# A change to a kernel

A Trainium2 kernel in raw Bass. Each change is traced through the code before it is run; then its result is given, and at the end why.

## The inputs

From the reference program:

~~~python
D_MODEL = 1024
BATCH = 1
SEQ = 256
DEPTH = 2
N_HEADS = 16
HEAD_DIM = D_MODEL // N_HEADS
N_MIXERS = 2
DILATED_GROUPS = ((128, 1), (512, 4), (2048, 16))
N_DIL_GROUPS = len(DILATED_GROUPS)
N_KV_HEADS = 4
Q_PER_KV = N_HEADS // N_KV_HEADS
Q_BLOCK = 128
GRID_W = 64
ROPE_THETA = 10000.0
D_FF = (7 * D_MODEL) // 2
N_EXPERTS = 8
TOP_K = 2
N_MOD = 6
EPS = 1e-6
NEG_INF = -1e30
kernel_name = 'hybrid_dilated_axial_moe_encoder'
_drawn_inputs = setup_inputs
def setup_inputs(seed: int = 0) -> dict:
    key = jax.random.key(seed)
    ks = jax.random.split(key, 18)
    f32 = jnp.float32
    D = D_MODEL
    def nrm(k, shape, fan_in):
        return jax.random.normal(k, shape, f32) * (fan_in ** -0.5)
    return {
        'x': jax.random.normal(ks[0], (BATCH, SEQ, D), f32),
        'c': jax.random.normal(ks[1], (BATCH, D), f32),
        'mod_w': nrm(ks[2], (DEPTH, D, N_MOD * D), D),
        'mod_b': 0.02 * jax.random.normal(ks[3], (DEPTH, N_MOD * D), f32),
        'norm_g': 1.0 + 0.02 * jax.random.normal(ks[4], (DEPTH, 4, D), f32),
        'l0_w_in': nrm(ks[5], (D, N_DIL_GROUPS * 3 * D), D),
        'l0_w_out': nrm(ks[6], (D, D), D),
        'l0_ffn_w_gate': nrm(ks[7], (D, D_FF), D),
        'l0_ffn_w_up': nrm(ks[8], (D, D_FF), D),
        'l0_ffn_w_down': nrm(ks[9], (D_FF, D), D_FF),
        'l1_w_in': nrm(ks[10], (D, D + 2 * N_KV_HEADS * HEAD_DIM), D),
        'l1_q_norm_g': 1.0 + 0.02 * jax.random.normal(ks[11], (HEAD_DIM,), f32),
        'l1_k_norm_g': 1.0 + 0.02 * jax.random.normal(ks[12], (HEAD_DIM,), f32),
        'l1_w_out': nrm(ks[13], (D, D), D),
        'l1_router_w': nrm(ks[14], (D, N_EXPERTS), D),
        'l1_exp_w_gate': nrm(ks[15], (N_EXPERTS, D, D_FF), D),
        'l1_exp_w_up': nrm(ks[16], (N_EXPERTS, D, D_FF), D),
        'l1_exp_w_down': nrm(ks[17], (N_EXPERTS, D_FF, D), D_FF),
    }
def setup_inputs(seed=0):
    import zlib
    import numpy as np
    out = dict(_drawn_inputs(seed))
    spreads = {}
    factors = {'l1_q_norm_g': 3.654, 'l1_k_norm_g': 3.653}
    for name, (base, spread) in spreads.items():
        noise = np.random.default_rng([zlib.crc32(name.encode()), seed]).standard_normal(out[name].shape)
        drawn = base * np.exp(spread * noise) if base else spread * noise
        out[name] = __import__('jax').numpy.asarray(drawn.astype(out[name].dtype))
    for name, factor in factors.items():
        out[name] = (out[name] * factor).astype(out[name].dtype)
    return out
~~~

## The kernel

This version passes the check below. Parts that the changes do not touch are left out, as marked.

~~~python
from contextlib import ExitStack
import numpy as np
import concourse.bass as bass
from concourse import mybir
F32 = mybir.dt.float32
F32R = mybir.dt.float32r
BF16 = mybir.dt.bfloat16
I32 = mybir.dt.int32
ALU = mybir.AluOpType
ACT = mybir.ActivationFunctionType
AX = mybir.AxisListType.X
DGE_RING = 3072
# ... lines 13 to 18 left out
P = 128
D = 1024
T = 256
NT = T // P
KC = D // P
NH = 16
DH = D // NH
NKV = 4
# ... lines 27 to 29 left out
FF = 3584
NE = 8
NEXTRA = 6
HP = P // 2
# ... lines 34 to 36 left out
BANK = 512
RAW = 6
SPL = 3
MRAW = 4
TILE = 2048
# ... lines 42 to 44 left out
M_FFN = M_WO0 + 4
NHALF = FF // 256
M_IN1 = M_FFN + 3 * NHALF
# ... lines 48 to 51 left out
NF = FF // 512
PASSES = ("S", "L", "S", "S", "S", "S", "M", "M")
# ... lines 54 to 58 left out
def has_a(kind):
    return kind in "ML"
def has_b(kind):
    return kind in "SL"
def steps_a(q):
    return NF * sum(has_a(kind) for kind in (PASSES + ("M",))[:q])
WIDE = 1
def sequence():
    steps = [(0, i) for i in range(NF)]
    wide = 0
# ... lines 69 to 76 left out
def steps_b(q, i):
    return sum(has_b(PASSES[u]) for u, _ in SEQ[:SEQ.index((q, i))])
# ... lines 79 to 104 left out
    for tt in range(NT):
# ... lines 106 to 122 left out
def build(nc, dram, out):
    ctx = ExitStack()
    with ctx:
        def sb(name, shape, dt=F32):
            return ctx.enter_context(nc.sbuf_tensor(name, shape, dt))
        def sem(name):
            return ctx.enter_context(nc.semaphore(name))
        raw = [sb(f"raw{i}", [P, TILE]) for i in range(RAW)]
        whi = [sb(f"whi{i}", [P, TILE], F32R) for i in range(SPL)]
        wlo = [sb(f"wlo{i}", [P, TILE], F32R) for i in range(SPL)]
# ... lines 133 to 137 left out
        ahi = sb("ahi", [P, KC, T], F32R)
        alo = sb("alo", [P, KC, T], F32R)
# ... lines 140 to 143 left out
        ccol = sb("ccol", [P, KC])
        mcol = sb("mcol", [P, 12, KC])
        acol = sb("acol", [P, 4, KC])
        gcol = sb("gcol", [P, 4, KC])
# ... lines 148 to 154 left out
        ht = arena[:, 0:KC * T].rearrange("p (k t) -> p k t", k=KC)
# ... lines 156 to 164 left out
        QT1 = arena[:, 6144:8192].rearrange("p (j t) -> p j t", j=KC)
# ... lines 166 to 173 left out
        hhi = sb("hhi", [P, BANK], F32R)
        hlo = sb("hlo", [P, BANK], F32R)
# ... lines 176 to 183 left out
        hhb = sb("hhb", [P, 4, P], F32R)
        xgb = arena[:, 12544:13056].rearrange("p (k t) -> p k t", k=KC)
# ... lines 186 to 189 left out
        xg = arena[:, 7168:8192].rearrange("p (k t) -> p k t", k=KC)
# ... lines 191 to 194 left out
        rw = sb("rw", [P, KC, NE])
# ... lines 196 to 221 left out
        ps = ctx.enter_context(nc.psum_tensor("ps", [P, 8 * BANK], F32))
        def bank(b, a=0, z=BANK):
            return ps[:, b * BANK + a:b * BANK + z]
        vectors = sem("vectors")
        setup = sem("setup")
        dist_landed = sem("dist_landed")
        zeroed = sem("zeroed")
# ... lines 229 to 234 stand in the diff
        colsum = sem("colsum")
        mcol_done = sem("mcol_done")
        turned = sem("turned")
        cols = sem("cols")
        c_act = sem("c_act")
        sq_done = sem("sq_done")
# ... lines 241 to 274 left out
        hlo_done = sem("hlo_done")
# ... lines 276 to 291 left out
        scat = sem("scat")
        y_add = sem("y_add")
        gb_copied = sem("gb_copied")
        ub_copied = sem("ub_copied")
# ... lines 296 to 312 left out
        def norm_of(k, post):
            at = ((k // 2) * 4 + (k % 2) * 2 + post) * KC
            return vcol[:, at:at + KC]
        def waits(eng, s, value):
            if not isinstance(value, int) or value > 0:
                eng.wait_ge(s, value)
        @block.sync
        def _(sp):
            def fetch(s, rr, src, dims):
                waits(sp, lo_done, s - RAW + 1 + 6 * rr)
# ... lines 323 to 354 left out
            def down(h, s, rr):
                fetch(s, rr, rows_of(dram["l0_ffn_w_down"], h * 256), (2, D))
            gate_up(0, M_FFN, 0)
            with sp.Fori(0, (NHALF - 2) // 2) as i:
# ... lines 359 to 361 left out
            gate_up(NHALF - 1, M_FFN + 3 * NHALF - 4, 0)
            down(NHALF - 2, M_FFN + 3 * NHALF - 2, 0)
            down(NHALF - 1, M_FFN + 3 * NHALF - 1, 0)
            for k in range(N_IN1):
                fetch(M_IN1 + k, 0, columns(dram["l1_w_in"], 256 * k), (KC, 256))
            for k in range(4):
                fetch(M_WO1 + k, 0, rows_of(dram["l1_w_out"], 256 * k), (2, D))
# ... lines 369 to 371 left out
            def e_down(e, i, s, rr):
                waits(sp, lo_done, s + 1 - RAW + 1 + 6 * rr)
# ... lines 374 to 383 left out
            def e_down_static(e, i, s):
                for k in range(2):
                    fetch(s + k, 0, dram["l1_exp_w_down"][bass.ds(e, 1), i * 512 + 256 * k:i * 512 + 256 * k + 256, :]
                          .rearrange("a (k p) c -> p (a k) c", p=P), (2, D))
            def expert_tiles(q, e, following, rr=0):
                for i in range(1, NF):
# ... lines 390 to 395 left out
                if following is None:
                    e_down(e, NF - 1, s, rr)
                else:
                    e_gate(following, 0, s, rr)
                    e_up(following, 0, s + 2, rr)
                    e_down(e, NF - 1, s + 4, rr)
                    e_gate(following, 1, s + 6, rr)
            chosen = [0]
            for n, (q, i) in enumerate(SEQ):
                if (q, i) == (WIDE, 0):
# ... lines 406 to 417 left out
            with sp.Fori(0, loops) as p:
                e = sp.value_load(ids[0:1, bass.ds(p + FIRST_M, 1)], min_val=0, max_val=NE - 1)
                following = sp.value_load(ids[0:1, bass.ds(p + FIRST_M + 1, 1)], min_val=0, max_val=NE - 1)
                expert_tiles(FIRST_M, e, following, NF * p)
            e = sp.value_load(ids[0:1, bass.ds(loops + FIRST_M, 1)], min_val=0, max_val=NE - 1)
            expert_tiles(FIRST_M, e, None, NF * loops)
# ... lines 424 to 431 left out
        def _(pool):
            def fetch_vector(layer, v):
                for kc in range(KC):
                    waits(pool, mod_used, 48 * layer + 8 * v + kc - MRAW + 1)
                    src = dram["mod_w"][layer, kc * P:(kc + 1) * P, bass.ds(v * D, D)]
                    pool.dma_start(mraw[kc % MRAW][:, :], src).then_inc(mod_landed[kc % MRAW], 16)
            fetch_vector(0, 0)
            with pool.Fori(1, 6) as v:
                fetch_vector(0, v)
            with pool.Fori(0, 6) as v:
                fetch_vector(1, v)
        @block.scalar
# ... lines 444 to 450 stand in the diff
                for tt in range(NT):
                    if wait_for:
                        act.wait_ge(*wait_for[tt])
                    act.activation(xo[:, tt, :], srcs[tt], ACT.Square,
                                   accum_out=ss[:, c, tt:tt + 1]).then_inc(sq_done, 1)
                act.wait_ge(rs_done, 2 * c + 1)
                act.activation(rstd[:, c, :], rms[:, c, :], ACT.Sqrt).then_inc(sqrt_done, 1)
            def modulated(k, split=True):
                act.wait_ge(acol_done, k + 1)
                for q in range(2):
                    act.wait_ge(xT_done, 4 * k + q + 1)
                    for j in range(2):
                        kc = 2 * q + j
                        ins = act.activation(ht[:, kc, :], bank(4 + q % 2, j * T, j * T + T), ACT.Identity,
                                             bias=shift_of(k)[:, kc:kc + 1], scale=acol[:, k, kc:kc + 1])
                    ins.then_inc(ht_done, 1)
                if split:
                    for q in range(4):
# ... lines 469 to 472 left out
                        act.activation(ahi[:, 2 * q:2 * q + 2, :], ht[:, 2 * q:2 * q + 2, :],
                                       ACT.Copy).then_inc(ahi_done, 1)
            def gate_row(k):
                act.wait_ge(gbp_done, k + 1)
                act.activation(gb[:, :], ps[:, 4 * BANK:6 * BANK], ACT.Copy).then_inc(gb_done, 1)
# ... lines 478 to 489 left out
            for s in range(SPL):
                high(s)
            modulated(0)
            with act.Fori(0, 2) as half:
                for k in range(N_QKV_HALF):
                    g, n, c = k // 6, k // 2 % 3, k % 2
                    act.wait_ge(w_used, k + 1 + N_QKV_HALF * half)
# ... lines 497 to 505 left out
                    high(k + SPL, 3 * half)
                for t in range(12):
# ... lines 508 to 514 left out
                    if 2 <= t <= 9:
                        u = t - 2
                        act.wait_ge(pt_done, 8 * half + u + 1)
                        act.activation(PT[:, u % 2, :, :].rearrange("p r k -> p (r k)"), ps[:, 4 * BANK:6 * BANK],
                                       ACT.Copy).then_inc(pte_a, 1)
                    if t >= 5 and t % 2:
                        jp = (t - 5) // 2
                        act.wait_ge(pv_done, 8 * half + 2 * jp + 2)
                        act.activation(oT[:, bass.ds(half * 4 + jp, 1), :].rearrange("p a t -> p (a t)"),
                                       bank(6 + jp % 2, 0, T), ACT.Copy).then_inc(o_done, 1)
            def mixer_out(at, m, sub, pairs):
                for q in range(4):
                    act.wait_ge(o_done, pairs - 6 + 2 * q)
                    act.activation(ahi[:, 2 * q:2 * q + 2, :], oT[:, 2 * q:2 * q + 2, :],
                                   ACT.Copy).then_inc(ahi_done, 1)
                for j in range(3):
                    high(m + j + SPL)
                gate_row(sub)
                squares_out(1 + 4 * (sub // 2), sub, m + 4)
                high(m + 3 + SPL)
            def squares_out(c, sub, used):
                squares(c, [ps[:, 2 * tt * BANK:2 * (tt + 1) * BANK] for tt in range(NT)],
                        [(first_out, sub + 1), (w_used, used)])
# ... lines 538 to 542 left out
            def silu(f, used):
                act.wait_ge(w_used, used)
                waits(act, h_ready, f)
                act.activation(sgl, bank(4), ACT.Silu).then_inc(silu_done, 1)
            def hidden_high(f):
                act.wait_ge(t_done, f + 1 - NHALF)
                act.activation(hhi[:, :], bank(6), ACT.Copy).then_inc(hhi_done, 1)
            def dense_high(f, used):
                act.wait_ge(h_ready, f + 1)
                act.wait_ge(w_used, used)
                act.activation(hhi[:, :], hsb, ACT.Copy).then_inc(hhi_done, 1)
# ... lines 554 to 572 left out
            for k in range(N_IN1):
                act.wait_ge(w_used, M_IN1 + k + 1)
# ... lines 575 to 592 left out
            for t in range(20):
# ... lines 594 to 601 left out
                if t >= 5 and t % 2:
                    i = (t - 5) // 2
                    act.wait_ge(pv_done, 16 + 2 * i + 2)
                    act.activation(oT[:, i, :], bank(6 + i % 2, 0, T), ACT.Copy).then_inc(o_done, 1)
# ... lines 606 to 610 left out
            def evacuate_gather(dst, hi, n, b, unit, earlier):
                act.wait_ge(gath, unit)
                waits(act, glo_done, earlier)
                for kc in range(KC):
                    ins = act.activation(dst[:, kc, :], ps[:, b * BANK + kc * n:b * BANK + (kc + 1) * n], ACT.Identity,
# ... lines 616 to 618 left out
                if hi is not None:
                    act.activation(hi, dst, ACT.Copy).then_inc(ghi_done, 1)
            def tail_of(q):
                return (alo if q == WIDE else ahi)[:, :, P:P + HP]
            def evacuate_gathers(q, b, p=0):
                unit = gathers(q) + p
                if has_a(PASSES[q]):
                    unit = unit + 1
                    same = q == FIRST_M + 1
                    evacuate_gather(xg, None if same else ahi[:, :, 0:P], P, b, unit, unit - 1)
                if has_b(PASSES[q]):
                    both = has_a(PASSES[q])
                    evacuate_gather(xgb, tail_of(q), HP, b + 2 * both, unit + 1, unit - both)
            def step(q, i, before, rr=0, tiles=6, aside=None, early=None, left=None):
                s, kind = tile_of(q, i), PASSES[q]
                high(s + SPL, rr)
                if left is not None:
                    act.wait_ge(w_used, s)
                    act.activation(ye, ps[:, 0:2 * BANK], ACT.Copy).then_inc(ye_done, 1)
                if before is not None and has_b(PASSES[before[0]]):
                    n = steps_b(*before) + 1
                    act.wait_ge(tb_done, n)
                    act.activation(sb_s, bank(7, 0, 4 * HP), ACT.Silu).then_inc(sb_silu, 1)
                    act.wait_ge(hb_done, n)
                    act.activation(hhb[:, :, 0:HP], sb_h, ACT.Copy).then_inc(bhi_done, 1)
                if has_a(kind):
                    silu(NHALF + steps_a(q) + i + rr, s + 2 + 6 * rr)
                high(s + 1 + SPL, rr)
                if has_b(kind):
                    act.wait_ge(w_used, s + 2)
                    act.activation(sb_g, bank(2), ACT.Copy).then_inc(gb_copied, 1)
                if early:
                    early()
                if before is not None and has_a(PASSES[before[0]]):
                    hidden_high(NHALF + steps_a(before[0]) + before[1] + rr)
                high(s + 2 + SPL, rr)
                if has_b(kind):
                    act.wait_ge(w_used, s + 4)
                    act.activation(sb_u, bank(3), ACT.Copy).then_inc(ub_copied, 1)
                if aside:
                    aside()
                for j in range(3, tiles):
                    high(s + j + SPL, rr)
            def high_again(p, s, rr):
                act.wait_ge(w_used, s + 4 + 6 * rr)
                act.activation(ahi[:, :, 0:P], xg, ACT.Copy).then_inc(ghi_done, 1)
            def expert_pass(q, p=0, final=False):
                rr = NF * p
# ... lines 667 to 670 left out
                for i in range(1, NF):
                    step(q, i, (q, i - 1), rr, 5 if final and i == NF - 1 else 6, aside.get(i))
                if final:
                    hidden_high(NHALF + steps_a(q) + NF - 1 + rr)
                    gate_row(3)
                    act.wait_ge(w_used, tile_of(q + 1, 0) + 2 + 6 * rr)
                else:
                    step(q + 1, 0, (q, NF - 1), rr)
                    act.wait_ge(w_used, tile_of(q + 1, 1) + 6 * rr)
                act.activation(ye, ps[:, 0:2 * BANK], ACT.Copy).then_inc(ye_done, 1)
            evacuate_gathers(0, 4)
            act.activation(warm[:, :], ones[:, 0:1], ACT.Silu)
            for n, (q, i) in enumerate(SEQ):
                aside, early = None, None
                if i == 5 and q == 0:
                    aside = lambda: evacuate_gathers(WIDE, 4)
                elif i % 2 == 0 and q == WIDE:
                    early = lambda: evacuate_gathers(WIDE + 1 + i // 2, 6)
                elif i == 5 and q == FIRST_M - 1:
                    aside = lambda: evacuate_gathers(FIRST_M, 4)
                left = SEQ[n - 2] if n >= 2 and SEQ[n - 2][1] == NF - 1 and SEQ[n - 2][0] != WIDE else None
                step(q, i, SEQ[n - 1] if n else None, 0, 6 if n else 4, aside, early, left)
            act.wait_ge(w_used, tile_of(FIRST_M, 1))
            act.activation(ye, ps[:, 0:2 * BANK], ACT.Copy).then_inc(ye_done, 1)
            act.wait_ge(routed, 2)
            loops = act.value_load(ids[0:1, LOOPS:LOOPS + 1], min_val=1, max_val=NEXTRA + 1)
            with act.Fori(0, loops) as p:
                expert_pass(FIRST_M, p)
            expert_pass(FIRST_M, loops, True)
            act.wait_ge(y_add, 1 + 4 * (FIRST_M + loops))
            squares(7, [yacc[:, tt, :] for tt in range(NT)])
        @block.tensor
# ... lines 703 to 712 stand in the diff
                return whi[s % SPL][:, a:z], wlo[s % SPL][:, a:z]
            def tokens_by_columns(b, s, rr=0, stage=None):
                ready(s, rr)
                for tt in range(NT):
                    for kc in range(KC):
# ... lines 718 to 724 stand in the diff
                for c in range(2):
                    for kc in range(KC):
# ... lines 727 to 733 stand in the diff
                for q in range(4):
                    if q >= 2:
                        pe.wait_ge(ht_done, 2 * k + q - 1)
                        if after:
                            after(q - 2)
                    for j in range(2):
# ... lines 740 to 744 left out
            def column_sums(V, b=7):
                pe.wait_ge(mod_used, 8 * V + 8)
                waits(pe, mcol_done, V)
                for kc in range(KC):
                    ins = pe.matmul(bank(b, kc, kc + 1), acc[:, kc * P:(kc + 1) * P], ones[:, 0:1], start=True, stop=True)
                ins.then_inc(colsum, 1)
            def spread_gate(sub):
                pe.wait_ge(dg_done, sub + 1)
                for kc in range(KC):
                    ins = pe.matmul(ps[:, 4 * BANK + kc * P:4 * BANK + (kc + 1) * P], ones, dg[:, kc * P:(kc + 1) * P],
                                    start=True, stop=True)
                ins.then_inc(gbp_done, 1)
            def idle_products(b, events, n=4):
                for s, value in events:
                    pe.wait_ge(s, value)
                    for _ in range(n):
                        pe.matmul(bank(b), zb[:, :], zb[:, :].unsqueeze(1).broadcast_to([P, BANK // P, P]),
                                  start=True, stop=True, skip_group_check=True)
# ... lines 763 to 774 left out
            with pe.Fori(0, 2) as half:
# ... lines 776 to 784 left out
                def scores(v):
# ... lines 786 to 791 left out
                    for g, keys, at in ((0, slice(0, T), 0), (1, own, T), (2, own, T + P)):
# ... lines 793 to 798 left out
                for t in range(11):
# ... lines 800 to 812 left out
                    if t >= 3:
# ... lines 814 to 819 left out
                        for c, (kt, g) in enumerate(((0, 0), (1, 0), (tt, 1), (tt, 2))):
                            for r in range(2):
                                j = 2 * jp + r
                                ins = pe.matmul(ps[64 * r:64 * r + DH, (6 + jp % 2) * BANK + tt * P:
                                                   (6 + jp % 2) * BANK + tt * P + P],
# ... lines 825 to 827 left out
            def mixer_out(k, m, sub):
                for j in range(4):
                    pe.wait_ge(alo_done, 4 * k + j + 1)
                    ready(m + j)
                    if j == 3:
                        spread_gate(sub)
                    for tt in range(NT):
                        for n in range(2):
                            for kk in range(2):
# ... lines 837 to 843 stand in the diff
            mixer_out(1, M_WO0, 0)
            through_boundary(0)
            transpose_stream(1, lambda: pe.wait_ge(xn_done, 4))
            def open_banks(n):
                for b in range(n):
                    pe.matmul(bank(b), zb[:, :], zb[:, :].unsqueeze(1).broadcast_to([P, BANK // P, P]), start=True, stop=False, skip_group_check=True)
            def hidden_T(f):
                pe.wait_ge(h_ready, f + 1)
# ... lines 852 to 868 stand in the diff
                pe.wait_ge(silu_done, f)
# ... lines 870 to 876 stand in the diff
            idle_products(6, ((htv_done, 3),))
            pe.wait_ge(htv_done, 4)
            columns_by_tokens(4, M_FFN, 0, 2)
            columns_by_tokens(5, M_FFN + 1)
            with pe.Fori(0, (NHALF - 2) // 4) as i:
                for k in range(4):
                    dense_step(4 * i + k + 1, M_FFN + 2 + 3 * k, 2 * i, V_FFN + 2 * i + k // 2 if k % 2 else None)
# ... lines 884 to 890 stand in the diff
            for k in range(N_IN1):
                if k >= 2:
                    pe.wait_ge(in1_evac, k - 1)
                tokens_by_columns(k % 2, M_IN1 + k, 0, 3 if k == 0 else None)
            idle_products(6, [(rope, ROPE_END - n) for n in (9, 7, 5, 3, 1)], 3)
# ... lines 896 to 905 left out
            def scores(u):
# ... lines 907 to 911 left out
                for r in range(2):
                    ins = pe.matmul(bank(2 * (u % 2) + r, 0, T), QT1[64 * r:64 * r + 64, i, tt * P:tt * P + P],
# ... lines 914 to 916 left out
            for t in range(19):
# ... lines 918 to 927 left out
                if t >= 3:
# ... lines 929 to 932 left out
                    for r in range(2):
                        for tk in range(NT):
                            at = D + NKV * DH + i // 2 * DH
                            ins = pe.matmul(ps[64 * r:64 * r + DH, (6 + i % 2) * BANK + tt * P:
                                               (6 + i % 2) * BANK + tt * P + P],
# ... lines 938 to 942 left out
            def logits_part(q):
                for kc in (2 * q, 2 * q + 1):
                    for tt in range(NT):
                        ins = pe.matmul(bank(6 + tt, 0, NE), ht[:, kc, tt * P:tt * P + P], rw[:, kc, :],
                                        start=(kc == 0), stop=(kc == KC - 1))
# ... lines 948 to 956 left out
            for at, first, second in ((0, ones, ones), (NE, upper, None), (2 * NE, ones, upper)):
                pe.matmul(bank(5, at, at + NE), first, mask[0], start=True, stop=second is None)
# ... lines 959 to 961 left out
            def gather_block(sel, n, b):
                for kc in range(KC):
                    for tt in range(NT):
                        ins = pe.matmul(ps[:, b * BANK + kc * n:b * BANK + (kc + 1) * n], xo[:, tt, kc * P:(kc + 1) * P],
                                        sel[:, tt, :], start=(tt == 0), stop=(tt == 1))
                ins.then_inc(gath, 1)
            def gather(q, b, p=0):
                pe.wait_ge(sel_done, q + 1 + p)
                if has_a(PASSES[q]):
                    gather_block(Sel, P, b)
                    b += 2
                if has_b(PASSES[q]):
# ... lines 974 to 999 stand in the diff
                for at, half in ((0, sb_g), (4 * HP, sb_u)):
                    for fc in range(4):
                        ins = pe.matmul(bank(7, at + fc * HP, at + fc * HP + HP), half[:, fc * P:fc * P + P], fold,
                                        start=True, stop=True)
                ins.then_inc(tb_done, 1)
            def downs(q, i, s, rr, after=None):
                wide = q == WIDE
                if has_a(PASSES[q]):
# ... lines 1008 to 1035 stand in the diff
                from_q = [(SgT, ye)]
                if q == FIRST_M - 1:
                    from_q += [(SgTl[:, 0:2 * P], yea), (SgTl[:, 2 * P:4 * P], yeb)]
                if tt:
                    pe.wait_ge(y_add, 4 * (q - 2 + p) + 3)
                for n in range(2):
                    for k, (gates, y) in enumerate(from_q):
                        ins = pe.matmul(bank(b + n), gates[:, tt * P:tt * P + P], y[:, n * BANK:n * BANK + BANK],
                                        start=k == 0, stop=k == len(from_q) - 1)
                    ins.then_inc(scat, 1)
            def turn_gates(q, b, p=0):
                pe.wait_ge(sg_done, q + 1 + p)
                at = 0
                for here, gates in ((has_a(PASSES[q]), Sg), (has_b(PASSES[q]), Sgb)):
# ... lines 1050 to 1053 left out
            def step(q, i, before, p=0, middle=None, n=0):
                s, kind, rr = tile_of(q, i), PASSES[q], NF * p
                fold_before = None
                if before is not None and has_b(PASSES[before[0]]):
                    pe.wait_ge(gb_copied, steps_b(*before) + 1)
                    fold_before = lambda: folded_T(steps_b(*before) + 1)
                if i == 0:
                    pe.wait_ge(glo_done, gathers(q + 1) + p)
                if has_a(kind):
# ... lines 1063 to 1070 stand in the diff
                if middle:
                    waits(pe, yb_add, added)
                    middle()
                waits(pe, yb_add, added - 2)
                expert_tiles(q, 5, 3, s + 2, rr)
                if before is None:
                    return
                if before[1] == 0 and before[0] != WIDE:
                    waits(pe, ye_done, before[0] - 1 + p)
                downs(before[0], before[1], s + 4, rr, (q, i))
            def gather_next(q, p=0):
                if q == 0:
                    pe.wait_ge(selT_e, 1)
                else:
                    pe.wait_ge(y_add, 4 * (q - 1 + p) + 1)
                gather(q + 1, 2 if PASSES[q] == "M" else 4, p)
            def gather_after(i):
                pe.wait_ge(selT_e, WIDE + 1 + i // 2 if i else 1)
                gather(WIDE + 1 + i // 2, 6)
            def middle_of(q, i, p=0, final=False):
                if q == 0:
                    return {4: lambda: turn_gates(0, 6), 5: lambda: gather_next(0)}.get(i)
                if q == WIDE:
                    return (lambda: gather_after(i)) if i % 2 == 0 else None
                if (q, i) == (WIDE + 1, 1):
                    return lambda: turn_gates(WIDE, 6)
                if i in (2, 3):
                    return lambda: scatter(q, i - 2, 2 if PASSES[q] == "M" else 4, p)
                if PASSES[q] == "M":
# ... lines 1100 to 1105 left out
            def expert_pass(q, p=0, final=False):
                for i in range(1, NF):
                    step(q, i, (q, i - 1), p, middle_of(q, i, p, final))
                if final:
                    hidden_T(NHALF + steps_a(q) + NF - 1 + NF * p)
                    spread_gate(3)
                    downs(q, NF - 1, tile_of(q + 1, 0), NF * p)
                else:
                    step(q + 1, 0, (q, NF - 1), p)
# ... lines 1115 to 1125 left out
            pe.wait_ge(y_add, 4 * (FIRST_M - 1 + loops) + 1)
# ... lines 1127 to 1129 left out
        def _(dve):
            def low(s, rr=0):
                dve.wait_ge(hi_done, s + 1 + 6 * rr)
                waits(dve, w_used, s - SPL + 1 + 6 * rr)
                dve.tensor_tensor(wlo[s % SPL][:, :], raw[s % RAW][:, :], whi[s % SPL][:, :].bitcast(F32),
                                  ALU.subtract).then_inc(lo_done, 1)
            def mod_tile(V, kc):
                dve.wait_ge(mod_landed[kc % MRAW], 16 * (2 * V + kc // MRAW + 1))
                src, c = mraw[kc % MRAW][:, :], ccol[:, kc:kc + 1]
                if kc == 0:
                    waits(dve, colsum, V)
# ... lines 1141 to 1144 left out
            def mod_store(V, b=7):
                dve.wait_ge(colsum, V + 1)
                dve.tensor_tensor(mcol[:, bass.ds(V, 1), :].rearrange("p a k -> p (a k)"), bank(b, 0, KC),
                                  bcol[:, bass.ds(V * KC, KC)], ALU.add).then_inc(mcol_done, 1)
            def root(c):
                dve.wait_ge(sq_done, 2 * (c + 1))
                dve.tensor_scalar(rms[:, c, :], ss[:, c, :], 1.0 / D, EPS, ALU.mult, ALU.add).then_inc(rs_done, 1)
# ... lines 1152 to 1172 left out
            def low_stationary(k):
                for q in range(4):
                    dve.wait_ge(ahi_done, 4 * k + q + 1)
                    dve.tensor_tensor(alo[:, 2 * q:2 * q + 2, :], ht[:, 2 * q:2 * q + 2, :],
                                      ahi[:, 2 * q:2 * q + 2, :].bitcast(F32), ALU.subtract).then_inc(alo_done, 1)
# ... lines 1178 to 1248 left out
            def mixer_out(k, m, c, sub):
                for q in range(4):
                    dve.wait_ge(ahi_done, 4 * k + q + 1)
                    dve.tensor_tensor(alo[:, 2 * q:2 * q + 2, :], oT[:, 2 * q:2 * q + 2, :],
                                      ahi[:, 2 * q:2 * q + 2, :].bitcast(F32), ALU.subtract).then_inc(alo_done, 1)
# ... lines 1254 to 1265 left out
            def hidden(f, used):
                dve.wait_ge(silu_done, f + 1)
                dve.wait_ge(w_used, used)
                dve.tensor_tensor(hsb, sgl, bank(5), ALU.mult).then_inc(h_ready, 1)
            def hidden_low(f, src):
                dve.wait_ge(hhi_done, f + 1)
                dve.tensor_tensor(hlo[:, :], src, hhi[:, :].bitcast(F32), ALU.subtract).then_inc(hlo_done, 1)
            def dense_step(f, s, rr, V=None, between=()):
# ... lines 1274 to 1277 left out
                dve.wait_ge(hlo_done, f)
# ... lines 1279 to 1317 left out
            for k in range(N_IN1):
# ... lines 1319 to 1325 left out
                if k < 5:
# ... lines 1327 to 1337 left out
                    if n == 0:
                        dst = t1[:, :, k * 256:k * 256 + 256].rearrange("p t (h d) -> p t h d", d=DH)
                        chain(dve.tensor_tensor(dst, qk, t2[:, 1], ALU.add))
                    else:
                        dst = t1[:, :, D:D + 2 * NKV * DH].rearrange("p t (h c d) -> p t h c d", h=NKV, c=2)
# ... lines 1343 to 1346 left out
            for t in range(19):
                if t < 16:
# ... lines 1349 to 1351 left out
                    dve.tensor_reduce(nm[:, 2 * u:2 * u + 2], src[:, :, 0:T], AX, ALU.max, negate=True).then_inc(nm_done, 1)
# ... lines 1353 to 1409 left out
            dve.tensor_tensor(fold, ident[:, 0:HP], ident[:, HP:P], ALU.add).then_inc(fold_done, 1)
# ... lines 1411 to 1488 left out
            def add_scattered(q, tt, b, p=0):
                u = q - 2 + p
                dve.wait_ge(y_add, 1 + 4 * u + 2 * tt)
                for n in range(2):
                    dve.wait_ge(scat, 4 * u + 2 * tt + n + 1)
                    part_y = yacc[:, tt, n * BANK:n * BANK + BANK]
                    dve.tensor_tensor(part_y, part_y, bank(b + n), ALU.add).then_inc(y_add, 1)
            def gathered_low(q, p=0):
                unit = gathers(q) + p
                if has_a(PASSES[q]):
                    unit = unit + 1
                    dve.wait_ge(ghi_done, unit)
                    dve.tensor_tensor(alo[:, :, 0:P], xg, ahi[:, :, 0:P].bitcast(F32), ALU.subtract).then_inc(glo_done, 1)
# ... lines 1502 to 1550 left out
            def turned_gates(q, p=0):
# ... lines 1552 to 1554 left out
                else:
                    dve.tensor_copy(SgT, bank(7 if PASSES[q] == "M" else 6, 0, NT * P)).then_inc(selT_e, 1)
            def step(q, i, before, p=0, tiles=6, aside=None, post=None):
                s, kind, rr = tile_of(q, i), PASSES[q], NF * p
                if before is not None and has_b(PASSES[before[0]]):
                    n = steps_b(*before) + 1
                    dve.wait_ge(sb_silu, n)
                    waits(dve, blo_done, n - 1)
# ... lines 1563 to 1579 left out
                for j in range(3, tiles):
                    if j == 5 and before is not None and before[0] == WIDE:
                        dve.wait_ge(w_used, s + 6)
# ... lines 1583 to 1625 left out
            dve.memset(yacc, 0.0).then_inc(y_add, 1)
# ... lines 1627 to 1652 left out
~~~

## The check

Each version is built for the chip and then run in the instruction-level simulator with its race detector on. The run must end, and the outputs must be finite and agree with the reference within bounds. A version can fail by a data race, a semaphore race, a deadlock, NaN or inf, wrong values, a read of memory that it has not written, or a refusal by the build. The simulator fills memory that was never written with NaN and refuses most reads of bytes that still belong to an earlier tile.

## Change 1, to the kernel above

~~~diff
--- before.py
+++ after.py
@@ -229,6 +229,7 @@
         landed = [sem(f"landed{i}") for i in range(RAW)]
         hi_done = sem("hi_done")
         lo_done = sem("lo_done")
+        hi_used = sem("hi_used")
         w_used = sem("w_used")
         mod_landed = [sem(f"mod_landed{i}") for i in range(MRAW)]
         mod_used = sem("mod_used")
@@ -444,7 +445,8 @@
         def _(act):
             def high(s, rr=0):
                 act.wait_ge(landed[s % RAW], 16 * (s // RAW + 1) + 16 * rr)
-                waits(act, w_used, s - SPL + 1 + 6 * rr)
+                waits(act, hi_used, s - SPL + 1 + 6 * rr)
+                waits(act, lo_done, s - SPL + 1 + 6 * rr)
                 act.activation(whi[s % SPL][:, :], raw[s % RAW][:, :], ACT.Copy).then_inc(hi_done, 1)
             def squares(c, srcs, wait_for=None):
                 act.activation(warm[:, :], ones[:, 0:1], ACT.Sqrt)
@@ -703,10 +705,15 @@
         def _(pe):
             def ready(s, rr=0):
                 pe.wait_ge(lo_done, s + 1 + 6 * rr)
-            def products(dst, stat, mov, start, stop):
+            def products(dst, stat, mov, start, stop, last=False, weights_still=False):
                 pe.matmul(dst, stat[0], mov[0], start=start, stop=False, skip_group_check=True)
-                pe.matmul(dst, stat[0], mov[1], start=False, stop=False, skip_group_check=True)
-                return pe.matmul(dst, stat[1], mov[0], start=False, stop=stop, skip_group_check=True)
+                cross = ((stat[1], mov[0]), (stat[0], mov[1]))
+                if weights_still:
+                    cross = cross[::-1]
+                hi = pe.matmul(dst, *cross[0], start=False, stop=False, skip_group_check=True)
+                if last:
+                    hi.then_inc(hi_used, 1)
+                return pe.matmul(dst, *cross[1], start=False, stop=stop, skip_group_check=True)
             def act_T(kc, a, z):
                 return ahi[:, kc, a:z], alo[:, kc, a:z]
             def weights(s, a, z):
@@ -718,7 +725,8 @@
                         if stage is not None and tt == 0 and kc % 2 == 0:
                             pe.wait_ge(alo_done, 4 * stage + kc // 2 + 1)
                         ins = products(bank(b, tt * 256, tt * 256 + 256), act_T(kc, tt * P, tt * P + P),
-                                       weights(s, kc * 256, kc * 256 + 256), kc == 0, kc == KC - 1)
+                                       weights(s, kc * 256, kc * 256 + 256), kc == 0, kc == KC - 1,
+                                       tt == NT - 1 and kc == KC - 1)
                 ins.then_inc(w_used, 1)
             def columns_by_tokens(b, s, rr=0, stage=None):
                 ready(s, rr)
@@ -727,7 +735,7 @@
                         if stage is not None and c == 0 and kc % 2 == 0:
                             pe.wait_ge(alo_done, 4 * stage + kc // 2 + 1)
                         ins = products(bank(b, c * T, c * T + T), weights(s, kc * 256 + c * P, kc * 256 + c * P + P),
-                                       act_T(kc, 0, T), kc == 0, kc == KC - 1)
+                                       act_T(kc, 0, T), kc == 0, kc == KC - 1, c == 1 and kc == KC - 1, True)
                 ins.then_inc(w_used, 1)
             def transpose_stream(k, src_ready, after=None):
                 src_ready()
@@ -837,7 +845,7 @@
                                 kc = 2 * j + kk
                                 ins = products(bank(2 * tt + n), act_T(kc, tt * P, tt * P + P),
                                                weights(m + j, kk * D + n * BANK, kk * D + n * BANK + BANK),
-                                               kc == 0, kc == KC - 1)
+                                               kc == 0, kc == KC - 1, tt == NT - 1 and n == 1 and kk == 1)
                         if j == 3 and tt == 0:
                             ins.then_inc(first_out, 1)
                     ins.then_inc(w_used, 1)
@@ -852,17 +860,17 @@
                 for fc in range(4):
                     ins = pe.transpose(bank(6, fc * P, fc * P + P), hsb[:, fc * P:fc * P + P], ident)
                 ins.then_inc(t_done, 1)
-            def down_tile(f, s, rr, fc0, dense, last=False):
-                if fc0 == 0:
-                    pe.wait_ge(hlo_done, f + 1)
+            def down_tile(f, s, rr, last=False):
+                pe.wait_ge(hlo_done, f + 1)
                 ready(s, rr)
-                for tt in range(NT if dense else 1):
+                for tt in range(NT):
                     for n in range(2):
                         for k in range(2):
-                            fc = (2 * k + tt) if dense else fc0 + k
+                            fc = 2 * k + tt
                             ins = products(bank(2 * tt + n), (hhi[:, fc * P:fc * P + P], hlo[:, fc * P:fc * P + P]),
-                                           weights(s, k * D + n * BANK, k * D + n * BANK + BANK), False, last and k == 1)
-                    if dense and last and tt == 0:
+                                           weights(s, k * D + n * BANK, k * D + n * BANK + BANK), False, last and k == 1,
+                                           tt == NT - 1 and n == 1 and k == 1)
+                    if last and tt == 0:
                         ins.then_inc(first_out, 1)
                 ins.then_inc(w_used, 1)
             def dense_step(f, s, rr, V=None):
@@ -870,7 +878,7 @@
                 columns_by_tokens(4, s, rr)
                 pe.wait_ge(h_ready, f)
                 columns_by_tokens(5, s + 1, rr)
-                down_tile(f - 1, s + 2, rr, 0, True)
+                down_tile(f - 1, s + 2, rr)
                 if V is not None:
                     column_sums(V)
             open_banks(4)
@@ -884,7 +892,7 @@
             dense_step(NHALF - 1, M_FFN + 3 * NHALF - 4, 0)
             pe.wait_ge(h_ready, NHALF)
             spread_gate(1)
-            down_tile(NHALF - 1, M_IN1 - 1, 0, 0, True, last=True)
+            down_tile(NHALF - 1, M_IN1 - 1, 0, last=True)
             through_boundary(1)
             transpose_stream(2, lambda: pe.wait_ge(xn_done, 6))
             idle_products(6, ((htv_done, 5), (htv_done, 6)))
@@ -974,26 +982,32 @@
                     gather_block(Selb, HP, b)
             def tail_of(q):
                 return (alo if q == WIDE else ahi)[:, :, P:2 * P]
-            def half_products(b, stat, hi, lo, start, stop):
-                pe.matmul(bank(b), stat, hi, start=start, stop=False, skip_group_check=True)
-                return pe.matmul(ps[0:HP, b * BANK:(b + 1) * BANK], stat[:, 0:HP], lo, start=False, stop=stop,
-                                 skip_group_check=True)
+            def tile_products(s, rr, high, low):
+                pe.wait_ge(hi_done, s + 1 + 6 * rr)
+                for dst, stat, a, start in high:
+                    ins = pe.matmul(dst, stat, whi[s % SPL][:, a:a + BANK], start=start, stop=False, skip_group_check=True)
+                ins.then_inc(hi_used, 1)
+                ready(s, rr)
+                for dst, stat, a, stop in low:
+                    ins = pe.matmul(dst, stat, wlo[s % SPL][:, a:a + BANK], start=False, stop=stop, skip_group_check=True)
+                ins.then_inc(w_used, 1)
+            def half_bank(b):
+                return ps[0:HP, b * BANK:(b + 1) * BANK]
             def expert_tiles(q, ba, bb, s, rr, between=None):
                 for k in range(2):
                     if k and between:
                         between()
-                    ready(s + k, rr)
-                    if has_a(PASSES[q]):
-                        for kk in range(4):
-                            kc = 4 * k + kk
-                            ins = products(bank(ba), act_T(kc, 0, P), weights(s + k, kk * BANK, kk * BANK + BANK),
-                                           kc == 0, kc == KC - 1)
-                    if has_b(PASSES[q]):
-                        for kk in range(4):
-                            kc = 4 * k + kk
-                            hi, lo = weights(s + k, kk * BANK, kk * BANK + BANK)
-                            ins = half_products(bb, tail_of(q)[:, kc, :], hi, lo, kc == 0, kc == KC - 1)
-                    ins.then_inc(w_used, 1)
+                    high, low = [], []
+                    for kk in range(4):
+                        kc, a = 4 * k + kk, kk * BANK
+                        first, last = kc == 0, kc == KC - 1
+                        if has_a(PASSES[q]):
+                            high += [(bank(ba), ahi[:, kc, 0:P], a, first), (bank(ba), alo[:, kc, 0:P], a, False)]
+                            low += [(bank(ba), ahi[:, kc, 0:P], a, last)]
+                        if has_b(PASSES[q]):
+                            high += [(bank(bb), tail_of(q)[:, kc, :], a, first)]
+                            low += [(half_bank(bb), tail_of(q)[:, kc, 0:HP], a, last)]
+                    tile_products(s + k, rr, high, low)
             def folded_T(n):
                 pe.wait_ge(ub_copied, n)
                 waits(pe, hb_done, n - 1)
@@ -1008,28 +1022,25 @@
                     pe.wait_ge(hlo_done, NHALF + steps_a(q) + i + rr + 1)
                 if has_b(PASSES[q]):
                     pe.wait_ge(blo_done, steps_b(q, i) + 1)
+                if wide:
+                    pe.wait_ge(gb_copied, steps_b(*after) + 1)
+                    pe.wait_ge(ub_copied, steps_b(*after) + 1)
                 for k in range(2):
-                    ready(s + k, rr)
-                    if has_a(PASSES[q]):
-                        b = 4 if wide else 0
-                        for n in range(2):
-                            for kk in range(2):
-                                fc = 2 * k + kk
-                                ins = products(bank(b + n), (hhi[:, fc * P:fc * P + P], hlo[:, fc * P:fc * P + P]),
-                                               weights(s + k, kk * D + n * BANK, kk * D + n * BANK + BANK),
-                                               (i == 0 or wide) and fc == 0, (i == NF - 1 or wide) and fc == 3)
-                    if has_b(PASSES[q]):
-                        b = 2 if wide else 0
-                        if wide and k == 0:
-                            pe.wait_ge(gb_copied, steps_b(*after) + 1)
-                            pe.wait_ge(ub_copied, steps_b(*after) + 1)
-                        for n in range(2):
-                            for kk in range(2):
-                                fc = 2 * k + kk
-                                hi, lo = weights(s + k, kk * D + n * BANK, kk * D + n * BANK + BANK)
-                                ins = half_products(b + n, hhb[:, fc, :], hi, lo, (i == 0 or wide) and fc == 0,
-                                                    (i == NF - 1 or wide) and fc == 3)
-                    ins.then_inc(w_used, 1)
+                    high, low = [], []
+                    for n in range(2):
+                        for kk in range(2):
+                            fc, a = 2 * k + kk, kk * D + n * BANK
+                            first, last = (i == 0 or wide) and fc == 0, (i == NF - 1 or wide) and fc == 3
+                            if has_a(PASSES[q]):
+                                y = bank((4 if wide else 0) + n)
+                                h_hi, h_lo = hhi[:, fc * P:fc * P + P], hlo[:, fc * P:fc * P + P]
+                                high += [(y, h_hi, a, first), (y, h_lo, a, False)]
+                                low += [(y, h_hi, a, last)]
+                            if has_b(PASSES[q]):
+                                b = (2 if wide else 0) + n
+                                high += [(bank(b), hhb[:, fc, :], a, first)]
+                                low += [(half_bank(b), hhb[:, fc, 0:HP], a, last)]
+                    tile_products(s + k, rr, high, low)
             def scatter(q, tt, b, p=0):
                 pe.wait_ge(ye_done, q - 1 + p)
                 pe.wait_ge(selT_e, q + p)
@@ -1063,8 +1074,9 @@
                     pe.wait_ge(silu_done, NHALF + steps_a(q) + i + rr)
                 added = 4 * wide_before(n - 1) if n else 0
                 waits(pe, yb_add, added - 3)
-                if has_a(kind):
+                if q == WIDE:
                     waits(pe, yb_add, added)
+                    pe.wait_ge(y_add, 1 + 4 * ((i + 1) // 2))
                 expert_tiles(q, 4, 2, s, rr, fold_before)
                 if before is not None and has_a(PASSES[before[0]]):
                     hidden_T(NHALF + steps_a(before[0]) + before[1] + rr)
~~~

### Trace

1. The hunks in order.
   - New semaphore `hi_used`.
   - ACT `high` waits `hi_used` and `lo_done` in place of `w_used`; it touches `whi`.
   - PE `products` gains `last` and `weights_still`, and increments `hi_used` on its second matmul.
   - `tokens_by_columns`, `columns_by_tokens` and `mixer_out` pass `last`.
   - `down_tile` loses `fc0` and `dense`, and its two callers change.
   - `half_products` is replaced by `tile_products` and `half_bank`. `expert_tiles` and `downs` issue all `whi` products, then all `wlo` products, on banks 4/2, 5/3, 0/1, and 2 to 5 for WIDE.
   - The `gb_copied`/`ub_copied` waits move before both tiles of a wide `downs`.
   - PE `step` takes the full `yb_add` wait only for WIDE and adds a `y_add` wait.

2. Is `whi` free when `high` overwrites it? Its readers are DVE `low` and PE. `high(s)` now waits `hi_used >= s-2` and `lo_done >= s-2`. For s=3 both are 1, so tile 0 has been subtracted and its last `whi` product is done. With weights moving, `cross[0]` is `(stat[1], mov[0])`, which reads `whi`; the matmul after it reads `mov[1]`, `wlo`. With `weights_still`, the reversal makes `cross[0]` `(stat[0], mov[1])`, so `whi` is stationary; the last one takes `stat[1]`, `wlo`. In both forms nothing after the increment reads `whi`.

3. Is the increment issued once per tile, at the end?
   - Tokens: `tt == NT - 1 and kc == KC - 1` is trip 16 of 16.
   - Columns: `c == 1 and kc == KC - 1` is also the last.
   - `mixer_out` and `down_tile`: tt=1, n=1, kk or k=1 is the last of 8.
   - `tile_products` increments once, on its last high product.
   Each place also increments `w_used` once, so the counts match, `6 * rr` included. The QKV calls in lines 776 to 784 are left out, but the printed helpers carry the increment.

4. `wlo` is still guarded: `low(s)` waits `w_used >= s-2`, raised by the last low product. `raw` is freed by `lo_done`, and `low` waits `hi_done` first, so both readers of `raw` are done.

5. Did the removed `w_used` wait in `high` protect other ACT writes? In the expert `step`, `high(s + SPL)` used to give `w_used >= s+1`. It now gives `hi_used >= s+1`. The Trainium skill's TensorE page says matmuls start and complete in program order, so all of tile s-1 is still complete.
   - `hhb` is written after `hb_done`, which follows `tb_done` of this step, later on PE than the previous `downs`.
   - `hhi` waits `t_done`, likewise later.
   - `silu`, `sb_g`, `sb_u` and `ye` each carry an explicit `w_used` wait (s+2, s+2, s+4, s).
   - `ahi` from a gather waits `gath`, a later PE increment than the old reads. `high_again` waits `w_used` s+4.
   - The `ahi` copies in `mixer_out` wait `o_done`, behind PV products on PE.
   No write depended on the lost part of the wait.

6. `tile_products` starts on `hi_done`, before `low(s)`. Which reads did `lo_done` cover by DVE order?
   - `ahi`, `alo` and the tail are covered by `glo_done` at i=0.
   - `hhi`/`hlo` are covered by `hlo_done`, `hhb` by `blo_done`.
   - Bank 4: silu reads it, and PE waits `silu_done`.
   - Bank 5: `hidden` reads it, and `hidden_T` waits `h_ready` before bank 5 is rewritten.
   - Bank 2: `gb_copied` is waited before `expert_tiles`.
   - Bank 3: `folded_T` waits `ub_copied`.
   - Banks 0/1: the `start` at i=0 comes after `ye_done`.

7. Banks 4 and 5 have another reader. S passes scatter there and DVE adds them into `yacc`. A wide step writes bank 4 soon after, and the early start drops the `lo_done` cover. The new line is `pe.wait_ge(y_add, 1 + 4 * ((i + 1) // 2))`. `y_add` is 1 after the memset, and each scattered pass adds 4, u = q-2. i=0 needs 1. i=1 and 2 need 5, pass 2's scatter. i=3, 4 need 9, and i=5, 6 need 13. The four gathers at i=0, 2, 4, 6 serve passes 2 to 5, so wide step 2 comes after pass 2's scatters and 5 is the right count.

8. Could that wait hang at i=1? It needs wide step 1 placed after (2,3), where `scatter(q, 1)` is issued. The body of `sequence` is left out. The pattern (i+1)//2 fits a wide step before each S pass and one after its scatters. A wide step placed between the two scatters would also write bank 4 in its `downs` next to the scatter. DVE's lows in step (2,3) reach only tile s+8, waiting at most `w_used` s+6, which PE raises without entering the wide step, so DVE is not held by PE's wait. No cycle shows in printed lines.

9. The narrowed `yb_add` wait: M steps lose the full wait. (6,0) writes bank 4, where wide `downs` put output. The last wide step precedes pass 5, whose steps 2 and 3 run `middle` after `waits(pe, yb_add, added)` with added = 28. PE has thus already seen 28 before pass 6. For S steps, added-3 precedes bank 2 and added-2 precedes bank 3, as before.

10. Wide `downs`: banks 2 and 3 are overwritten only after `gb_copied` and `ub_copied` of the current step, now before the first high product. The ACT copies need `w_used` s+2 and s+4 in that step's numbering; both were raised by `expert_tiles` before `downs`. The ACT `high` calls before them need `hi_used` and `lo_done` of those finished tiles, and `hidden_high` needs the `hidden_T` already issued. No cycle. Banks 4/5: `hidden_T` and `hlo_done` cover their readers.

11. Accumulation after reordering. In the first tile, bank 4 gets `ahi` with start, then `alo` without; bank 2 gets its start separately. Lows come after, never with start. The PSUM page says `first_mm` clears the bank over the written quadrants; each bank gets one start, on its first product. In `downs`, fc=0 starts each of the banks n=0 and n=1 once, and only at i=0 or wide. `half_bank` writes partitions 0 to 63 with 64 stationary columns, inside the 128 already started. Stop falls on the last low product. The product set is unchanged: hi·hi, lo·hi, hi·lo. Only the rounding order moves.

12. `down_tile`: both callers use the new signature, fc = 2k + tt equals the old dense formula, and `hlo_done` is waited as before. The final `downs` with `after=None` has wide false, so `after` is not unpacked. Operand kinds and memories are unchanged.

13. Does the new `high` deadlock? `hi_used` reaches a value no later than `w_used`, and PE's old `ready` implied `lo_done` before `w_used`. Both conditions are weaker than the old one. PE waiting `hi_done` is weaker than `lo_done`. Only ACT waits `hi_used` and only PE raises it, in order.

14. Weighing. The riskiest new access is the early high product of a wide step into bank 4, against DVE's scatter adds. The added `y_add` wait closes it; its only uncertainty is the unseen sequence. For `whi` reuse, the order of `cross` closes the question. No fault follows from the printed lines, so the forecast is a pass.

Verdict before the run: it passes the check (chance of passing: 84 in 100).

### Result

The version passed the check. It also gave the right result on a Trainium2 chip.

## Why change 1 passed

A near version failed with a data race:

~~~text
PsumBankConflict: PSUM bank conflict (core 0): PE WRITE(ps) and the earlier DVE READ(ps) both use PSUM bank 4, partitions 0-31, and nothing orders them: the earlier instruction is DVE instruction #761 and engine PE is only synchronized with DVE instructions through #760.
Prior Instruction I-15405 : DVE TensorTensor wait:S[scat]>=3 out=[dt.float32@arena_set+5120:[[13312, 128], [1, 512]]] in=[dt.float32@arena_set+5120:[[13312, 128], [1, 512]], dt.float32@ps_set+2048:[[4096, 128], [1, 512]]] op=AluOpType.add  update:S[y_add]++1
[cut]
~~~

From that version to this one:

~~~diff
--- before.py
+++ after.py
@@ -1075,6 +1075,7 @@
                 added = 4 * wide_before(n - 1) if n else 0
                 waits(pe, yb_add, added - 3)
-                if has_a(kind):
+                if q == WIDE:
                     waits(pe, yb_add, added)
+                    pe.wait_ge(y_add, 1 + 4 * ((i + 1) // 2))
                 expert_tiles(q, 4, 2, s, rr, fold_before)
                 if before is not None and has_a(PASSES[before[0]]):
~~~

The easiest place to break was bank 4. DVE's `add_scattered` reads the scatter result there, and the next `WIDE` step overwrites it. `tile_products` now starts the `whi` products after `hi_done` alone. The `lo_done` wait, raised by DVE, comes only after them, so it no longer orders DVE's earlier reads before the first write. The added `pe.wait_ge(y_add, 1 + 4 * ((i + 1) // 2))` restores that order.

The near version lacks that line. Its message names a DVE add with `wait:S[scat]>=3` reading `ps_set+2048`, which is element 4 × 512, bank 4. In `add_scattered`, `scat` 3 means u=0, tt=1, n=0: pass 2, second scatter, first half. Its increment takes `y_add` to 4, and n=1 takes it to 5. PE was synchronized only through the instruction before, #760. The PE writer is not printed; it is likely the first product of wide step 1. For i=1 the new wait asks for 5, which covers both halves.

The deciding rule comes from the message: accesses by two engines to one PSUM bank and partitions need an order. The Trainium skill's PSUM page says the same per bank and quadrant. In the kernel before the change, `ready(s + k, rr)` stood before every product; DVE's own order behind `lo_done` likely covered the adds.

The trace in hindsight. The forecast was right. Step 7 decided it: it named DVE's scatter adds in bank 4 as the exposed read and counted the new wait as 1, 5, 9 and 13. The recount agrees, and the near version's message confirms the hazard. Step 8 rested on the left-out body of `sequence` and inferred where wide steps stand from the pattern of the count; the pass settles that no deadlock arises from that wait. Step 9's value of 28 rests on the unseen `wide_before`; seven wide steps times 4 gives it, and the pass fits. Step 3 left the QKV calls open, and the run settles that their counts match.

To carry over. When a PE product is moved ahead of a wait on another engine's semaphore, list the PSUM readers on that engine that the wait also ordered, here the scatter adds behind `lo_done`, and check that each has its own wait with the count reached by its last read.
